# A change to a kernel

A Trainium2 kernel in Tile for eight cores. Each change is traced through the code before it is run; then its result is given, and at the end why.

## The inputs

From the reference program:

~~~python
D_MODEL = 2048
BATCH = 1
SEQ = 512
DEPTH = 2
N_MIXERS = 2
N_FOX = (DEPTH + 1) // 2
N_RWKV = DEPTH // 2
FOX_HEAD_DIM = 64
FOX_HEADS = D_MODEL // FOX_HEAD_DIM
Q_BLOCK = 128
RWKV_HEAD_DIM = 64
RWKV_HEADS = D_MODEL // RWKV_HEAD_DIM
DECAY_LORA = max(32, int(round(1.8 * math.sqrt(D_MODEL) / 32)) * 32)
ICLR_LORA = max(32, int(round(1.8 * math.sqrt(D_MODEL) / 32)) * 32)
VRES_LORA = max(32, int(round(1.3 * math.sqrt(D_MODEL) / 32)) * 32)
N_SHIFT_MIX = 6
NORM_EPS = 1e-6
LNX_EPS = 64e-5
kernel_name = "fox_rwkv7_interleaved_adaln_trunk"
_drawn_inputs = setup_float32
def setup_float32(seed: int = 0) -> dict:
    key = jax.random.key(0)
    ks = iter(jax.random.split(key, 40))
    D, H = D_MODEL, FOX_HEADS
    def nrm(shape, scale):
        return jax.random.normal(next(ks), shape, jnp.float32) * scale
    def uni(shape, lo, hi):
        return jax.random.uniform(next(ks), shape, jnp.float32, minval=lo, maxval=hi)
    return {
        "x": nrm((BATCH, SEQ, D), 1.0),
        "c": nrm((BATCH, D), 1.0),
        "norm_w": 1.0 + nrm((DEPTH, D), 0.02),
        "w_mod": nrm((DEPTH, D, 3 * D), D ** -0.5),
        "b_mod": nrm((DEPTH, 3 * D), 0.02),
        "fox_w_in": nrm((N_FOX, D, 4 * D + H), D ** -0.5),
        "fox_b_f": uni((N_FOX, H), 1.0, 4.0),
        "fox_q_norm_w": 1.0 + nrm((N_FOX, FOX_HEAD_DIM), 0.02),
        "fox_k_norm_w": 1.0 + nrm((N_FOX, FOX_HEAD_DIM), 0.02),
        "fox_w_out": nrm((N_FOX, D, D), D ** -0.5),
        "rwkv_mu": uni((N_RWKV, N_SHIFT_MIX, D), 0.0, 1.0),
        "rwkv_w_in": nrm((N_RWKV, 4, D, D), D ** -0.5),
        "rwkv_w0": uni((N_RWKV, D), -6.0, -1.0),
        "rwkv_w1": nrm((N_RWKV, D, DECAY_LORA), D ** -0.5),
        "rwkv_w2": nrm((N_RWKV, DECAY_LORA, D), 0.5 * DECAY_LORA ** -0.5),
        "rwkv_a0": nrm((N_RWKV, D), 0.1),
        "rwkv_a1": nrm((N_RWKV, D, ICLR_LORA), D ** -0.5),
        "rwkv_a2": nrm((N_RWKV, ICLR_LORA, D), 0.5 * ICLR_LORA ** -0.5),
        "rwkv_v0": nrm((N_RWKV, D), 0.1),
        "rwkv_v1": nrm((N_RWKV, D, VRES_LORA), D ** -0.5),
        "rwkv_v2": nrm((N_RWKV, VRES_LORA, D), 0.5 * VRES_LORA ** -0.5),
        "rwkv_k_k": 0.85 + nrm((N_RWKV, D), 0.02),
        "rwkv_k_a": 1.0 + nrm((N_RWKV, D), 0.02),
        "rwkv_r_k": nrm((N_RWKV, RWKV_HEADS, RWKV_HEAD_DIM), 0.1),
        "rwkv_lnx_w": 1.0 + nrm((N_RWKV, D), 0.02),
        "rwkv_lnx_b": nrm((N_RWKV, D), 0.02),
        "rwkv_w_out": nrm((N_RWKV, D, D), D ** -0.5),
    }
def setup_float32(seed=0):
    import zlib
    import numpy as np
    out = dict(_drawn_inputs(seed))
    spreads = {}
    factors = {'norm_w': 3.114,
     'fox_q_norm_w': 8.0,
     'fox_k_norm_w': 8.0,
     'rwkv_a0': 3.169,
     'rwkv_v0': 2.924,
     'rwkv_lnx_w': 40.631,
     'rwkv_lnx_b': 39.123,
     'rwkv_k_k': 4.902,
     'rwkv_k_a': 2.676}
    for name, (base, spread) in spreads.items():
        noise = np.random.default_rng([zlib.crc32(name.encode()), seed]).standard_normal(out[name].shape)
        drawn = base * np.exp(spread * noise) if base else spread * noise
        out[name] = __import__('jax').numpy.asarray(drawn.astype(out[name].dtype))
    for name, factor in factors.items():
        out[name] = (out[name] * factor).astype(out[name].dtype)
    return out
def setup_inputs():
    return {k: jnp.asarray(v).astype(jnp.bfloat16) for k, v in setup_float32(0).items()}
~~~

## The kernel

This version passes the check below. Parts that the changes do not touch are left out, as marked.

~~~python
import math
import numpy as np
import ml_dtypes
from concourse import mybir
import concourse.bass as bass
BF = mybir.dt.bfloat16
F32 = mybir.dt.float32
F16 = mybir.dt.float16
ALU = mybir.AluOpType
ACT = mybir.ActivationFunctionType
AX = mybir.AxisListType
RG = [list(range(8))]
C8 = ("core_a", "core_b", "hbm")
LNEXP = "natural_log_exp_and_others"
# ... lines 15 to 58 left out
    return np.concatenate(cols, axis=1).astype(ml_dtypes.bfloat16), off
def kernel(tc, ins, outs):
    nc = tc.nc
    V, A, G, T = nc.vector, nc.scalar, nc.gpsimd, nc.tensor
    tab_np, off = _const_table()
    NT = tab_np.shape[1]
    tab = nc.inline_tensor(tab_np, name="const_tab")
    out = outs[0][0]
    def exchange(dst, src, pattern, kind):
        with tc.collective(replica_groups=RG, shared_outs=[dst], sems=1) as cc:
            (r,) = cc.sems
            inc = cc.remote_dma_broadcast_einops(dst, src, remote_sem=r, **{kind: pattern})
            cc.wait_inc(r, inc, acquire=[dst])
    from contextlib import ExitStack
    with tc.sbuf_pool(name="k", bufs=1) as kp, tc.sbuf_pool(name="w", bufs=1) as wp, \
            tc.sbuf_pool(name="fox", bufs=2) as fx, tc.psum_pool(name="ps", bufs=1) as pp:
        es = ExitStack()
        ea = es.enter_context(tc.sbuf_pool(name="early", bufs=2, reuse_waits="tile"))
        def big(shape, dt=BF):
            return fx.tile(shape, dt, name="bigt", tag="A", bufs=6)
        def ps(X, shape=(128, 512), dt=F32, tag="w"):
# ... lines 80 to 120 stand in the diff
        V.memset(lxe[:], 64e-5)
        lnb = kp.tile([128, 1], F32, name="lnb")
        V.memset(lnb[:], 0.5 * math.log(2.0 ** 20))
        col = kp.tile([128, 76], F32, name="col")
        def cols(src, n, a):
            p = ps("B", (128, n), BF)
            T.transpose(p[:], src[:], idb[0:n, 0:n])
# ... lines 128 to 139 stand in the diff
            for k in range(16):
                T.matmul(pm[:, b:b + 1], lhsT=wm0[k // 8][:, k % 8, b * 128:(b + 1) * 128], rhs=cact[:, k:k + 1], start=(k == 0), stop=(k == 15))
        mod0 = kp.tile([128, 4], F32, name="mod0")
        V.tensor_tensor(out=mod0[:], in0=pm[:], in1=col[:, 32:36], op=ALU.add)
# ... lines 144 to 146 left out
        V.scalar_tensor_tensor(out=g0[:], in0=mall[:, :, 2:4], scalar=1.0, in1=col[:, 16:32].rearrange("p (r b) -> p r b", b=2), op0=ALU.add, op1=ALU.mult)
        V.tensor_copy(out=xs[1][0:1, 0, 0:1], in_=mod0[0:1, 0:1])
        V.tensor_copy(out=xs[1][0:1, 1, 0:1], in_=mod0[0:1, 0:1])
# ... lines 150 to 152 left out
        fw = []
        for j in range(2):
            fw.append(big([128, 16, 256]))
# ... lines 156 to 161 stand in the diff
        ld(out=wf[:], in_=fwv[:, :, bass.ds(pid * 4 + 8192, 4)])
        bft = kp.tile([1, 4], BF, name="bft")
        ld(out=bft[:], in_=ins["fox_b_f"][0:1, :])
# ... lines 165 to 167 left out
        for i, (l, m) in enumerate(((0, 2), (1, 0), (1, 1), (1, 2))):
            ld(out=rr[2 * i:2 * i + 2, :], in_=ch(ins["b_mod"][l][bass.ds(pid * 256 + m * 2048, 256)]))
        ld(out=rr[8:10, :], in_=ch(ins["norm_w"][1][bass.ds(pid * 256, 256)]))
        for i, n in enumerate(("rwkv_w0", "rwkv_a0", "rwkv_v0", "rwkv_k_k", "rwkv_k_a", "rwkv_r_k", "rwkv_lnx_w", "rwkv_lnx_b")):
# ... lines 172 to 178 stand in the diff
            ld(out=d[:], in_=wmv[l][:, :, bass.ds(pid * 256 + m * 2048, 256)])
            wmr.append(d)
        xo = ea.tile([128, 4, 256], BF, name="xo", bufs=1)
        ld(out=xo[:], in_=ins["x"][0].rearrange("(t p) d -> p t d", p=128)[:, :, bass.ds(pid * 256, 256)])
        wout0 = fx.tile([128, 16, 256], BF, name="wout0", bufs=1)
        ld(out=wout0[:], in_=ins["fox_w_out"][0].rearrange("(k p) n -> p k n", p=128))
        l1w = wp.tile([128, 2, 256], BF, name="l1w")
        for n, o, w in (("rwkv_w1", 0, 96), ("rwkv_a1", 96, 96), ("rwkv_v1", 192, 64)):
            ld(out=l1w[:, :, o:o + w], in_=ins[n][0].rearrange("(k p) n -> p k n", p=128))
        l2w = wp.tile([96, 3, 256], BF, name="l2w")
# ... lines 189 to 200 stand in the diff
            A.activation(out=dst, in_=t1[:], func=ACT.Exp, scale=-0.5)
        hT = ea.tile([128, 16, 512], F16, name="hT", bufs=1)
        junk = ea.tile([128, 1024], BF, name="junk", bufs=1)
        junk2 = ea.tile([128, 1024], BF, name="junk2", bufs=1)
        for hf in range(2):
# ... lines 206 to 216 left out
            for k2 in range(8):
                pt = ps("AB"[k2 % 2], (128, 2, 256))
# ... lines 219 to 230 left out
        def proj(X, lhs, rhs, m=128, tag="w"):
            p = ps(X, tag=tag)
            for k in range(16):
                T.matmul(p[0:m, :], lhsT=lhs(k), rhs=rhs(k), start=(k == 0), stop=(k == 15))
            return p
        qk = {}
        for j, nm in ((0, "q"), (1, "k")):
            dst = fx.tile([128, 2, 512], F16, name="qk" + nm, bufs=1)
# ... lines 239 to 241 left out
            for b in range(2):
# ... lines 243 to 245 left out
                pn = ps("B")
                T.matmul(pn[:], lhsT=cb("blk"), rhs=sq[:], start=True, stop=True)
                ln = ea.tile([128, 512], F32, name="ln")
# ... lines 249 to 257 left out
        pb = ps("B", (128, 1))
# ... lines 259 to 264 left out
        V.tensor_copy(out=bf_c[0:68, :], in_=pb[0:68, :])
        fab = ea.tile([68, 512], F32, name="fab", bufs=1)
        fmn = ea.tile([68, 512], F32, name="fmn", bufs=1)
        A.activation(out=fab[:], in_=pf[0:68, :], func=ACT.Abs, bias=bf_c[0:68, :])
        A.activation(out=fab[:], in_=fab[:], func=ACT.Exp, scale=-1.0)
        A.activation(out=fab[:], in_=fab[:], func=ACT.Ln, bias=1.0)
        V.tensor_scalar(out=fmn[:], in0=pf[0:68, :], scalar1=bf_c[0:68, :], scalar2=0.0, op0=ALU.add, op1=ALU.min)
        cum = ea.tile([68, 512], F32, name="cum", bufs=1)
        V.tensor_tensor_scan(out=cum[:], data0=fmn[:], data1=fab[:], initial=0.0, op0=ALU.add, op1=ALU.subtract)
        chi = ea.tile([68, 512], BF, name="chi", bufs=1)
        cmd = ea.tile([68, 512], BF, name="cmd", bufs=1)
        cr = fx.tile([68, 512], BF, name="cr", bufs=1)
        V.tensor_scalar(out=chi[:], in0=cum[:], scalar1=-1.0, scalar2=None, op0=ALU.mult)
        V.scalar_tensor_tensor(out=fmn[:], in0=cum[:], scalar=-1.0, in1=chi[:], op0=ALU.mult, op1=ALU.subtract)
        V.tensor_copy(out=cmd[:], in_=fmn[:])
        V.tensor_copy(out=cr[0:32, :], in_=chi[0:32, :])
        V.tensor_copy(out=cr[32:64, :], in_=cmd[32:64, :])
        V.tensor_tensor(out=cr[64:68, :], in0=fmn[64:68, :], in1=cmd[64:68, :], op=ALU.subtract)
        vT = kp.tile([128, 2, 512], BF, name="vT")
        vtok = fx.tile([128, 4, 256], BF, name="vtok", bufs=1)
        for b in range(2):
            p = proj("A", lambda k: fw[2][:, k, b * 128:(b + 1) * 128], lambda k: hT[:, k, :])
            A.activation(out=vT[:, b, :], in_=p[:], func=ACT.Copy)
            pt = ps("B", (128, 4, 128), BF)
# ... lines 289 to 370 stand in the diff
        HP = [slice(0, 64), slice(64, 128)]
        hlast = kp.tile([128, 2, 2], F16, name="hlast")
        V.memset(hlast[:], 0.0)
        S = kp.tile([128, 2, 64], F32, name="S")
# ... lines 375 to 377 left out
        state = {"Sb": Sb0}
        def f32t():
# ... lines 380 to 402 stand in the diff
            for t in range(2):
                for c in range(2):
                    T.matmul(pss[:, t:t + 1], lhsT=sqx[:, c, t * 128:(t + 1) * 128], rhs=ones[:, 0:1], start=(c == 0), stop=(c == 1))
            st1 = kp.tile([128, 2], F32, name="st1%d" % hf)
            V.tensor_copy(out=st1[:], in_=pss[:])
            sta = kp.tile([128, 8, 2], F32, name="sta%d" % hf)
            exchange(sta[:], st1[:], "R p f -> S p R f", "repeat")
# ... lines 410 to 418 stand in the diff
            for t in range(2):
                T.matmul(pr1[:, t * 128:(t + 1) * 128], lhsT=r1[:, t:t + 1].broadcast_to([128, 128]), rhs=idf[:], start=True, stop=True)
            hq = wk.tile([128, 2, 258], F16, name="hq", bufs=1)
            V.tensor_copy(out=hq[:, :, 0:2], in_=hlast[:])
            for c in range(2):
                V.tensor_tensor(out=gx[:, c, :], in0=gx[:, c, :], in1=pr1[:], op=ALU.mult)
                V.tensor_scalar(out=hq[:, c, 2:258], in0=gx[:, c, :], scalar1=modr[:, 2 + c:3 + c], scalar2=None, op0=ALU.add)
            if hf == 0:
                V.tensor_copy(out=hlast[:], in_=hq[:, :, 256:258])
# ... lines 428 to 434 stand in the diff
                return m
            def gather(i, m):
                g = big([128, 8, 2, 256], F16)
                exchange(g[:], m[:], "R p b t -> S p R b t", "repeat")
                d[i] = g
# ... lines 440 to 451 left out
            lora1(mixof(1), 0, 0, 96)
            lora1(mixof(4), 1, 96, 96)
            mv = mixof(3)
# ... lines 455 to 478 stand in the diff
                return p
            def lora2(idx, w):
                p = ps(X, (128, 2, 256))
                for b in range(2):
                    T.matmul(p[:, b, :], lhsT=l2w[0:w, idx, b * 128:(b + 1) * 128], rhs=d["hall"][0:w, :, idx, :], start=True, stop=True, skip_group_check=True)
                return p
            def blk(rhs):
                p = ps(X, (128, 2, 256))
                T.matmul(p[:].rearrange("p b t -> p (b t)"), lhsT=cb("blk"), rhs=rhs[:].rearrange("p b t -> p (b t)"), start=True, stop=True)
                return p
# ... lines 489 to 510 stand in the diff
            V.tensor_tensor(out=D[:, :, :, 0:64], in0=cs, in1=ref.broadcast_to([128, 2, 4, 64]), op=ALU.subtract)
            V.tensor_tensor(out=D[:, :, :, 64:65], in0=cum_[:, :, 1:257].rearrange("p b (c t) -> p b c t", t=64)[:, :, :, 63:64], in1=ref, op=ALU.subtract)
            A.activation(out=Ep[:], in_=D[:], func=ACT.Exp, scale=c1)
            A.activation(out=En[:], in_=D[:, :, :, 1:65], func=ACT.Exp, scale=-c1)
            fd = wk.tile([128, 2, 5], F32, name="fd", bufs=1)
            V.tensor_tensor(out=fd[:, :, 0:3], in0=cs[:, :, 1:4, 32], in1=cs[:, :, 0:3, 32], op=ALU.subtract)
# ... lines 517 to 523 stand in the diff
            for b in range(2):
                A.activation(out=kkr[:, b, :], in_=pk[:, b, :], func=ACT.Copy, scale=col[:, 64 + b:65 + b])
                A.activation(out=sq[:, b, :], in_=pk[:, b, :], func=ACT.Square, scale=col[:, 64 + b:65 + b])
                V.tensor_scalar(out=kf[:, b, :], in0=tha[:, b, :], scalar1=ka[:, b:b + 1], scalar2=ka[:, 2 + b:3 + b], op0=ALU.mult, op1=ALU.add)
            V.tensor_tensor(out=kpr[:], in0=pk[:], in1=kf[:], op=ALU.mult)
# ... lines 529 to 543 stand in the diff
                return wk.tile([128, 8, 64], dt, name=nm, bufs=bufs)
            def prod(lhs, rhs):
                p = ps(X, (128, 8, 64))
# ... lines 547 to 550 left out
            def fm(t):
                return lambda P, j: t[P, j // 4, (j % 4) * 64:(j % 4) * 64 + 64]
# ... lines 553 to 558 stand in the diff
            p = prod(fm(Am), fm(Bm))
            V.tensor_tensor(out=Lm[:], in0=p[:], in1=mb("ls"), op=ALU.mult)
            Lo = {l: wk.tile([128, 8, 64], BF, name="Lo", bufs=3) for l in (2, 4, 8, 16, 32)}
            V.tensor_tensor(out=Lo[2][:], in0=Lm[:], in1=mb("lv2"), op=ALU.mult)
            V.tensor_tensor(out=X_[:], in0=Lm[:], in1=mb("lv1"), op=ALU.mult)
# ... lines 564 to 569 stand in the diff
                A.activation(out=PT[:], in_=p[:], func=ACT.Copy)
                py_ = prod(cm(X_), cm(PT))
                px_ = prod(cm(PT), cm(X_)) if l < 32 else None
# ... lines 573 to 584 stand in the diff
            V.tensor_tensor(out=ce(BF_[:]), in0=ce(Bm[:]), in1=fb, op=ALU.mult)
            V.tensor_tensor(out=ce(KF_[:]), in0=ce(Km[:]), in1=fb, op=ALU.mult)
            for src, dst in ((BF_, Bk), (KF_, Kk), (vv, Vk)):
                p = prod(fm(src), lambda P, j: idq[P, :])
# ... lines 589 to 595 stand in the diff
                V.scalar_tensor_tensor(out=rk[:, b, :], in0=prr[:, b, :], scalar=col[:, 68 + b:69 + b], in1=kpr[:, b, :], op0=ALU.mult, op1=ALU.mult)
            p = blk(rk)
            V.tensor_tensor(out=bon[:], in0=p[:], in1=vv[:], op=ALU.mult)
            p = prod(fm(Bm), fm(Rm))
# ... lines 600 to 605 stand in the diff
                for b in range(2):
                    V.tensor_scalar(out=Sn[:, b, :], in0=S[:, b, :], scalar1=Ft[:, b, 4:5], scalar2=None, op0=ALU.mult)
                    V.tensor_scalar(out=S[:, b, :], in0=S[:, b, :], scalar1=Ft[:, b, 4:5], scalar2=None, op0=ALU.mult)
                Sb = Sn
            py = ps(X, (128, 2, 256), tag="y")
            for c in range(4):
# ... lines 612 to 631 left out
                    Sn = wk.tile([128, 2, 64], BF, name="Sb")
# ... lines 633 to 636 left out
                for b in range(2):
                    o = slice(c * 64, (c + 1) * 64)
                    for P in HP:
                        T.matmul(py[P, b, o], lhsT=Sb[P, b, :], rhs=Rm[P, b, o], start=True, stop=False, skip_group_check=True)
# ... lines 641 to 654 stand in the diff
            T.matmul(pc[:].rearrange("p b t -> p (b t)"), lhsT=cb("cen"), rhs=yb[:].rearrange("p b t -> p (b t)"), start=True, stop=True)
# ... lines 656 to 658 left out
            ln = f32t()
            A.activation(out=ln[:], in_=pvv[:], func=ACT.Ln, scale=1.0 / 64, bias=lxe[:])
            A.activation(out=ln[:], in_=ln[:], func=ACT.Exp, scale=-0.5)
            yg = t2("yg", bufs=1)
            for b in range(2):
                V.scalar_tensor_tensor(out=ln[:, b, :], in0=pc[:, b, :], scalar=col[:, 70 + b:71 + b], in1=ln[:, b, :], op0=ALU.mult, op1=ALU.mult)
                V.scalar_tensor_tensor(out=ln[:, b, :], in0=ln[:, b, :], scalar=col[:, 72 + b:73 + b], in1=bon[:, b, :], op0=ALU.add, op1=ALU.add)
# ... lines 666 to 675 stand in the diff
                    for b in range(2):
                        T.matmul(pf2[:], lhsT=ya[:, r, b, t * 128:(t + 1) * 128], rhs=wout1[:, r * 2 + b, :], start=(r == 0 and b == 0), stop=(r == 7 and b == 1))
                xo2 = wk.tile([128, 256], F32, name="xo2", bufs=1)
                V.tensor_tensor(out=xo2[:], in0=pf2[:], in1=grow[:], op=ALU.mult)
                x2 = wk.tile([128, 256], BF, name="x2")
                V.tensor_tensor(out=x2[:], in0=xo2[:], in1=d["x1k"][:, t, :], op=ALU.add)
                fa = big([128, 8, 256])
# ... lines 683 to 692 stand in the diff
~~~

## The check

Each version is built for the chip and then run in the instruction-level simulator with its race detector on. The run must end, and the outputs must be finite and agree with the reference within bounds. A version can fail by a data race, a semaphore race, a deadlock, NaN or inf, wrong values, a read of memory that it has not written, or a refusal by the build. The simulator fills memory that was never written with NaN and refuses most reads of bytes that still belong to an earlier tile. Tile gives a tile its slot at its first write; tiles of one tag take their slots in the order in which the code first writes them, while other ready work may be reordered; a deadlock over slots is found when the kernel is built.

## Change 1, to the kernel above

~~~diff
--- before.py
+++ after.py
@@ -80,41 +80,37 @@
             return pp.tile(list(shape), dt, name="pst", tag=tag + X, bufs={"w": 3, "y": 1}[tag])
         pid = nc.sync.partition_id()
         ld = nc.sync.dma_start
-        al = nc.scalar.dma_start
         ch = lambda a: a.rearrange("(k p) -> k p", p=128)
         rc = kp.tile([16, 128], BF, name="rc")
         ld(out=rc[:], in_=ch(ins["c"][0]))
         ctab = kp.tile([128, NT], BF, name="ctab")
         cb = lambda n: ctab[:, off[n][0]:off[n][1]]
-        al(out=ctab[:, 0:128], in_=tab[:, 0:128])
+        ld(out=ctab[:, 0:128], in_=tab[:, 0:128])
         rb = kp.tile([20, 128], BF, name="rb")
-        al(out=rb[0:16, :], in_=ch(ins["norm_w"][0]))
+        nc.scalar.preload_act_table_set(LNEXP)
         wmv = [ins["w_mod"][l].rearrange("(k p) n -> p k n", p=128) for l in range(2)]
         wm0 = [big([128, 8, 512]) for _ in range(2)]
         for half in range(2):
             for j in range(2):
                 ld(out=wm0[half][:, :, j * 256:(j + 1) * 256],
                    in_=wmv[0][:, half * 8:half * 8 + 8, bass.ds(pid * 256 + j * 2048, 256)])
+        for half in range(2):
             ld(out=rb[16 + half * 2:18 + half * 2, :], in_=ch(ins["b_mod"][0][bass.ds(pid * 256 + half * 2048, 256)]))
+        ld(out=rb[0:16, :], in_=ch(ins["norm_w"][0]))
         xs = [big([128, 2, 2048]) for _ in range(2)]
         xsrc = lambda t: ins["x"][0][t * 128:(t + 1) * 128, :]
         for t in range(2):
             ld(out=xs[0][:, t, :], in_=xsrc(t))
-        al(out=ctab[:, 128:NT], in_=tab[:, 128:NT])
         rr = kp.tile([40, 128], BF, name="rr")
-        for i, n in enumerate(("fox_q_norm_w", "fox_k_norm_w")):
-            for r in range(2):
-                al(out=rr[38 + i:39 + i, r * 64:r * 64 + 64], in_=ins[n][0:1, :])
-        al(out=rr[10:22, :], in_=ins["rwkv_mu"][0].rearrange("i (k p) -> (i k) p", p=128))
         idb = cb("id")
         idf = kp.tile([128, 128], F32, name="idf")
         V.tensor_copy(out=idf[:], in_=idb)
         idh = kp.tile([128, 128], F16, name="idh")
-        V.tensor_scalar(out=idh[:], in0=idb, scalar1=0.5, scalar2=None, op0=ALU.mult)
+        V.tensor_scalar(out=idh[:], in0=idb, scalar1=1.0, scalar2=None, op0=ALU.mult)
         ones = kp.tile([128, 128], BF, name="ones")
         G.memset(ones[:], 1.0)
-        onesc = kp.tile([128, 1], F32, name="onesc")
-        G.memset(onesc[:], 1.0)
+        zeroc = kp.tile([128, 1], F32, name="zeroc")
+        G.memset(zeroc[:], 0.0)
         eps_t = kp.tile([128, 1], F32, name="eps_t")
         V.memset(eps_t[:], 1e-6)
         lxe = kp.tile([128, 1], F32, name="lxe")
@@ -128,12 +124,12 @@
             V.tensor_copy(out=col[:, a:a + n], in_=p[:])
         cols(rc, 16, 0)
         th = kp.tile([128, 16], F32, name="thc")
-        A.activation(out=th[:], in_=col[:, 0:16], func=ACT.Tanh, scale=0.5)
         cact = kp.tile([128, 16], F16, name="cact")
-        ch2 = kp.tile([128, 16], F32, name="ch2")
-        V.tensor_scalar(out=ch2[:], in0=col[:, 0:16], scalar1=0.5, scalar2=None, op0=ALU.mult)
-        V.scalar_tensor_tensor(out=cact[:], in0=th[:], scalar=1.0, in1=ch2[:], op0=ALU.add, op1=ALU.mult)
-        nc.scalar.preload_act_table_set(LNEXP)
+        V.tensor_scalar(out=th[:], in0=col[:, 0:16], scalar1=-80.0, scalar2=None, op0=ALU.max)
+        A.activation(out=th[:], in_=th[:], func=ACT.Exp, scale=-1.0)
+        V.tensor_scalar(out=th[:], in0=th[:], scalar1=1.0, scalar2=None, op0=ALU.add)
+        V.reciprocal(out=th[:], in_=th[:])
+        V.tensor_tensor(out=cact[:], in0=th[:], in1=col[:, 0:16], op=ALU.mult)
         cols(rb, 20, 16)
         pm = ps("A", (128, 4))
         for b in range(4):
@@ -156,6 +152,12 @@
             if j == 0:
                 V.tensor_copy(out=fw[0][0:1, 0, 0:1], in_=mod0[0:1, 0:1])
                 V.tensor_copy(out=fw[0][0:1, 8, 0:1], in_=mod0[0:1, 0:1])
+            if j == 1:
+                ld(out=ctab[:, 128:NT], in_=tab[:, 128:NT])
+                for i, n in enumerate(("fox_q_norm_w", "fox_k_norm_w")):
+                    for r in range(2):
+                        ld(out=rr[38 + i:39 + i, r * 64:r * 64 + 64], in_=ins[n][0:1, :])
+                ld(out=rr[10:22, :], in_=ins["rwkv_mu"][0].rearrange("i (k p) -> (i k) p", p=128))
             for half in range(2):
                 ld(out=fw[j][:, half * 8:half * 8 + 8, :], in_=fwv[:, half * 8:half * 8 + 8, bass.ds(pid * 256 + j * 2048, 256)])
         wf = ea.tile([128, 16, 4], BF, name="wf", bufs=1)
@@ -172,7 +174,7 @@
             src = ins[n][0]
             if n == "rwkv_r_k":
                 src = src.rearrange("h n -> (h n)")
-            al(out=rr[22 + 2 * i:24 + 2 * i, :], in_=ch(src))
+            ld(out=rr[22 + 2 * i:24 + 2 * i, :], in_=ch(src))
         wmr = []
         for l, m in ((0, 2), (1, 0), (1, 1), (1, 2)):
             d = big([128, 16, 256])
@@ -189,12 +191,15 @@
         for i, (n, w) in enumerate((("rwkv_w2", 96), ("rwkv_a2", 96), ("rwkv_v2", 64))):
             ld(out=l2w[0:w, i, :], in_=ins[n][0])
         rwv = ins["rwkv_w_in"][0].rearrange("j (k p) n -> j p k n", p=128)
-        rw = {}
-        for j in (1, 2, 0, 3):
-            rw[j] = wp.tile([128, 16, 256], BF, name="rw%d" % j)
-            ld(out=rw[j][:], in_=rwv[j])
+        rw = {j: wp.tile([128, 16, 256], BF, name="rw%d" % j) for j in range(4)}
         wout1 = wp.tile([128, 16, 256], BF, name="wout1")
-        ld(out=wout1[:], in_=ins["rwkv_w_out"][0].rearrange("(k p) n -> p k n", p=128))
+        def late_loads(gate):
+            for j in (1, 2, 0, 3):
+                V.tensor_copy(out=rw[j][0:1, 0, 0:1], in_=gate)
+            V.tensor_copy(out=wout1[0:1, 0, 0:1], in_=gate)
+            for j in (1, 2, 0, 3):
+                ld(out=rw[j][:], in_=rwv[j])
+            ld(out=wout1[:], in_=ins["rwkv_w_out"][0].rearrange("(k p) n -> p k n", p=128))
         def rstd(dst, src, n, nm):
             t1 = kp.tile([128, n], F32, name=nm + "a")
             A.activation(out=t1[:], in_=src, func=ACT.Ln, scale=1.0 / 2048, bias=eps_t[:])
@@ -289,82 +294,148 @@
             for t in range(4):
                 T.transpose(pt[:, t, :], vT[:, b, t * 128:(t + 1) * 128], idb)
             V.tensor_copy(out=vtok[:, :, b * 128:(b + 1) * 128], in_=pt[:])
-        ogs = []
-        oall = []
-        def attention(hf):
-            po = ps("A", (128, 2, 256), tag="y")
-            for i in range(hf * 2, hf * 2 + 2):
-                for h in range(4):
-                    b, hp = h // 2, h % 2
-                    P = slice(hp * 64, hp * 64 + 64)
-                    nk = (i + 1) * 128
-                    s = ps("A")
-                    T.matmul(s[:, 0:nk], lhsT=cb("sel%d" % h)[0:68, :], rhs=cr[:, 0:nk], start=True, stop=False)
-                    T.matmul(s[:, nk - 128:nk], lhsT=idb, rhs=cb("caus"), start=False, stop=False)
-                    T.matmul(s[:, 0:nk], lhsT=qk["q"][P, b, i * 128:(i + 1) * 128], rhs=qk["k"][P, b, 0:nk], start=False, stop=True)
-                    nm = fx.tile([128, 1], F32, name="nm", bufs=4)
-                    V.tensor_reduce(out=nm[:], in_=s[:, 0:nk], axis=AX.X, op=ALU.max, negate=True)
-                    pr = fx.tile([128, 512], F16, name="pr", bufs=3)
-                    rsum = fx.tile([128, 1], F32, name="rsum", bufs=4)
-                    A.activation(out=pr[:, 0:nk], in_=s[:, 0:nk], func=ACT.Exp, bias=nm[:], accum_out=rsum[:])
-                    ri = fx.tile([128, 1], F32, name="ri", bufs=4)
-                    V.reciprocal(out=ri[:], in_=rsum[:])
-                    dgi = fx.tile([128, 128], F16, name="dgi", bufs=2)
-                    V.tensor_scalar(out=dgi[:], in0=idh[:], scalar1=ri[:], scalar2=None, op0=ALU.mult)
-                    pt = ps("A")
-                    for kb in range(i + 1):
-                        T.matmul(pt[:, kb * 128:(kb + 1) * 128], lhsT=pr[:, kb * 128:(kb + 1) * 128], rhs=dgi[:], start=True, stop=True)
-                    pT = fx.tile([128, 512], F16, name="pT", bufs=3)
-                    if h < 3:
-                        A.activation(out=pT[:, 0:nk], in_=pt[:, 0:nk], func=ACT.Copy)
-                    else:
-                        V.tensor_copy(out=pT[:, 0:nk], in_=pt[:, 0:nk])
-                    for kb in range(i + 1):
-                        T.matmul(po[P, b, (i % 2) * 128:(i % 2) * 128 + 128], lhsT=vtok[:, kb, h * 64:(h + 1) * 64], rhs=pT[:, kb * 128:(kb + 1) * 128], start=(kb == 0), stop=(kb == i), skip_group_check=True)
+        ogs, oall, pos = [], [], []
+        zs = fx.tile([128, 2, 512], BF, name="zs", bufs=1)
+        def sigmoid(zc):
+            A.activation(out=zc, in_=zc, func=ACT.Exp, scale=-1.0)
+            A.activation(out=zc, in_=zc, func=ACT.Ln, bias=1.0)
+            A.activation(out=zc, in_=zc, func=ACT.Exp, scale=-1.0)
+        def zfox(hf):
+            p = ps("B", (128, 2, 256), tag="y")
+            for b in range(2):
+                for k in range(16):
+                    T.matmul(p[:, b, :], lhsT=fw[3][:, k, b * 128:(b + 1) * 128], rhs=hT[:, k, hf * 256:(hf + 1) * 256], start=(k == 0), stop=(k == 15), skip_group_check=True)
+                    if k % 4 == 3:
+                        yield
+            tz = ea.tile([128, 2, 256], F32, name="ln")
+            V.tensor_scalar(out=tz[:], in0=p[:], scalar1=-80.0, scalar2=None, op0=ALU.max)
+            sigmoid(tz[:])
+            V.tensor_tensor(out=zs[:, :, hf * 256:(hf + 1) * 256], in0=tz[:], in1=p[:], op=ALU.mult)
+            yield
+        units = [(0, [0, 1, 2, 3]), (1, [0, 1]), (1, [2, 3])] + [(i, [h]) for i in (2, 3) for h in range(4)]
+        def score(u):
+            i, hs = units[u]
+            n, nk = len(hs), (i + 1) * 128
+            s = ps("A", (128, n, nk))
+            for j, h in enumerate(hs):
+                b, hp = h // 2, h % 2
+                P = slice(hp * 64, hp * 64 + 64)
+                T.matmul(s[:, j, :], lhsT=cb("sel%d" % h)[0:68, :], rhs=cr[:, 0:nk], start=True, stop=False, skip_group_check=True)
+                T.matmul(s[:, j, nk - 128:nk], lhsT=idb, rhs=cb("caus"), start=False, stop=False, skip_group_check=True)
+                T.matmul(s[:, j, :], lhsT=qk["q"][P, b, i * 128:(i + 1) * 128], rhs=qk["k"][P, b, 0:nk], start=False, stop=True, skip_group_check=True)
+            nm = fx.tile([128, n], F32, name="nm", bufs=3)
+            V.tensor_reduce(out=nm[:], in_=s[:], axis=AX.X, op=ALU.max, negate=True)
+            pr = fx.tile([128, n, nk], F16, name="pr", bufs=3)
+            rsum = fx.tile([128, n], F32, name="rsum", bufs=3)
+            for j in range(n):
+                A.activation(out=pr[:, j, :], in_=s[:, j, :], func=ACT.Exp, bias=nm[:, j:j + 1], accum_out=rsum[:, j:j + 1])
+            return pr, rsum
+        def trans(u, pr, rsum):
+            i, hs = units[u]
+            n, nk = len(hs), (i + 1) * 128
+            ri = fx.tile([128, n], F32, name="ri", bufs=3)
+            V.reciprocal(out=ri[:], in_=rsum[:])
+            dgi = fx.tile([128, n, 128], F16, name="dgi", bufs=2)
+            for j in range(n):
+                V.tensor_scalar(out=dgi[:, j, :], in0=idh[:], scalar1=ri[:, j:j + 1], scalar2=None, op0=ALU.mult)
+            pt = ps("A", (128, n, nk))
+            for j in range(n):
+                for kb in range(i + 1):
+                    T.matmul(pt[:, j, kb * 128:(kb + 1) * 128], lhsT=pr[:, j, kb * 128:(kb + 1) * 128], rhs=dgi[:, j, :], start=True, stop=True, skip_group_check=True)
+            pT = fx.tile([128, n, nk], F16, name="pT", bufs=2)
+            if u % 3 != 2:
+                A.activation(out=pT[:], in_=pt[:], func=ACT.Copy)
+            else:
+                V.tensor_copy(out=pT[:], in_=pt[:])
+            return pT
+        def pvmm(u, pT):
+            i, hs = units[u]
+            if i % 2 == 0 and hs[0] == 0:
+                pos.append(ps("A", (128, 2, 256), tag="y"))
+            for j, h in enumerate(hs):
+                b, hp = h // 2, h % 2
+                P = slice(hp * 64, hp * 64 + 64)
+                for kb in range(i + 1):
+                    T.matmul(pos[-1][P, b, (i % 2) * 128:(i % 2) * 128 + 128], lhsT=vtok[:, kb, h * 64:(h + 1) * 64], rhs=pT[:, j, kb * 128:(kb + 1) * 128], start=(kb == 0), stop=(kb == i), skip_group_check=True)
+        def finish_og(hf):
             og = fx.tile([128, 2, 256], BF, name="og", bufs=2)
-            V.tensor_tensor(out=og[:], in0=po[:], in1=zs[:, :, hf * 256:(hf + 1) * 256], op=ALU.mult)
-            ogs.append(og)
-        def gather_og(hf):
+            V.tensor_tensor(out=og[:], in0=pos[-1][:], in1=zs[:, :, hf * 256:(hf + 1) * 256], op=ALU.mult)
             oa = big([128, 8, 2, 256])
-            exchange(oa[:], ogs[hf][:], "R p b t -> S p R b t", "repeat")
+            exchange(oa[:], og[:], "R p b t -> S p R b t", "repeat")
             oall.append(oa)
-        zs = fx.tile([128, 2, 512], BF, name="zs", bufs=1)
-        for b in range(2):
-            p = proj("B", lambda k: fw[3][:, k, b * 128:(b + 1) * 128], lambda k: hT[:, k, :])
-            tz = ea.tile([128, 512], F32, name="tz")
-            A.activation(out=tz[:], in_=p[:], func=ACT.Tanh, scale=0.5)
-            V.scalar_tensor_tensor(out=zs[:, b, :], in0=tz[:], scalar=1.0, in1=p[:], op0=ALU.add, op1=ALU.mult)
-        attention(0)
-        gather_og(0)
-        prm = ps("B", (128, 8), tag="y")
-        for b in range(8):
-            for k in range(16):
-                T.matmul(prm[:, b:b + 1], lhsT=wmr[b // 2][:, k, (b % 2) * 128:(b % 2) * 128 + 128], rhs=cact[:, k:k + 1], start=(k == 0), stop=(k == 15))
+            return og
+        def attention():
+            sc = score(0)
+            tr = None
+            for u in range(len(units)):
+                nx = score(u + 1) if u + 1 < len(units) else None
+                pT = trans(u, *sc)
+                yield
+                if tr is not None:
+                    pvmm(u - 1, tr)
+                if u == 3:
+                    yield "half"
+                tr, sc = pT, nx
+            pvmm(len(units) - 1, tr)
+            yield "half"
+        def run(*gens):
+            gens = list(gens)
+            while gens:
+                for g in list(gens):
+                    try:
+                        next(g)
+                    except StopIteration:
+                        gens.remove(g)
         modr = kp.tile([128, 8], F32, name="modr")
-        V.tensor_tensor(out=modr[:], in0=prm[:], in1=col[:, 36:44], op=ALU.add)
         g1 = kp.tile([128, 2], F32, name="g1")
-        V.scalar_tensor_tensor(out=g1[:], in0=modr[:, 4:6], scalar=1.0, in1=col[:, 44:46], op0=ALU.add, op1=ALU.mult)
-        pg = ps("B", (128, 256))
-        for b in range(2):
-            T.matmul(pg[:, b * 128:(b + 1) * 128], lhsT=modr[:, 6 + b:7 + b].broadcast_to([128, 128]), rhs=idf[:], start=True, stop=True)
         grow = kp.tile([128, 256], F32, name="grow")
-        V.tensor_copy(out=grow[:], in_=pg[:])
         xoT = fx.tile([128, 2, 512], BF, name="xoT", bufs=1)
-        for b in range(2):
-            pt = ps("B", (128, 4, 128), BF)
-            for t in range(4):
-                T.transpose(pt[:, t, :], xo[:, t, b * 128:(b + 1) * 128], idb)
-            V.tensor_copy(out=xoT[:, b, :], in_=pt[:].rearrange("p t c -> p (t c)"))
-        hb = kp.tile([128, 6], F32, name="hb")
-        V.tensor_scalar(out=hb[:], in0=col[:, 58:64], scalar1=0.5, scalar2=None, op0=ALU.mult)
         ka = kp.tile([128, 4], F32, name="ka")
-        V.tensor_scalar(out=ka[:, 0:2], in0=col[:, 66:68], scalar1=0.5, scalar2=None, op0=ALU.mult)
-        V.tensor_scalar(out=ka[:, 2:4], in0=col[:, 66:68], scalar1=-0.5, scalar2=1.0, op0=ALU.mult, op1=ALU.add)
-        attention(1)
-        gather_og(1)
+        def modrest():
+            V.tensor_copy(out=ka[:, 0:2], in_=col[:, 66:68])
+            V.tensor_scalar(out=ka[:, 2:4], in0=col[:, 66:68], scalar1=-1.0, scalar2=1.0, op0=ALU.mult, op1=ALU.add)
+            for b in range(2):
+                pt = ps("B", (128, 4, 128), BF)
+                for t in range(4):
+                    T.transpose(pt[:, t, :], xo[:, t, b * 128:(b + 1) * 128], idb)
+                A.activation(out=xoT[:, b, :], in_=pt[:].rearrange("p t c -> p (t c)"), func=ACT.Copy)
+                yield
+            prm = ps("B", (128, 8))
+            for b in range(8):
+                for k in range(16):
+                    T.matmul(prm[:, b:b + 1], lhsT=wmr[b // 2][:, k, (b % 2) * 128:(b % 2) * 128 + 128], rhs=cact[:, k:k + 1], start=(k == 0), stop=(k == 15))
+                    if k == 15:
+                        yield
+            V.tensor_tensor(out=modr[:], in0=prm[:], in1=col[:, 36:44], op=ALU.add)
+            V.scalar_tensor_tensor(out=g1[:], in0=modr[:, 4:6], scalar=1.0, in1=col[:, 44:46], op0=ALU.add, op1=ALU.mult)
+            yield
+            pg = ps("B", (128, 256))
+            for b in range(2):
+                T.matmul(pg[:, b * 128:(b + 1) * 128], lhsT=modr[:, 6 + b:7 + b].broadcast_to([128, 128]), rhs=idf[:], start=True, stop=True)
+            A.activation(out=grow[:], in_=pg[:], func=ACT.Copy)
+            yield
+        ga = attention()
+        zg = zfox(0)
+        while True:
+            r = next(ga)
+            for _ in range(4):
+                next(zg, None)
+            if r == "half":
+                break
+        run(zg)
+        og0 = finish_og(0)
+        late_loads(og0[0:1, 0, 0:1])
+        fill = [zfox(1), modrest()]
+        for n in range(4):
+            next(ga)
+            for _ in range(5):
+                if fill and next(fill[0], "end") == "end":
+                    fill.pop(0)
+        for g in fill:
+            run(g)
         es.close()
         wk = es.enter_context(tc.sbuf_pool(name="rwk", bufs=2, reuse_waits="tile"))
-        c1 = -0.5 * math.exp(-0.5)
+        c1 = -math.exp(-0.5)
         ce = lambda a: a.rearrange("p b (c t) -> p b c t", t=64)
         mb = lambda n: cb(n).unsqueeze(1).broadcast_to([128, 8, 64])
         idq = cb("idc")
@@ -380,23 +451,19 @@
             return wk.tile([128, 2, 256], F32, name="f32t", bufs=4)
         def b16t():
             return wk.tile([128, 2, 256], BF, name="b16t", bufs=5)
+        mids = {}
         def mid(hf):
             X = "BA"[hf]
-            d = {}
+            d = mids[hf] = {}
             px = ps(X, (128, 2, 256), tag="y")
             for c in range(2):
                 for r in range(8):
                     for b in range(2):
                         T.matmul(px[:, c, :], lhsT=wout0[:, r * 2 + b, c * 128:(c + 1) * 128], rhs=oall[hf][:, r, b, :], start=(r == 0 and b == 0), stop=(r == 7 and b == 1), skip_group_check=True)
+            yield
             x1T = wk.tile([128, 2, 256], F32, name="x1T", bufs=1)
             for c in range(2):
                 V.scalar_tensor_tensor(out=x1T[:, c, :], in0=px[:, c, :], scalar=modr[:, c:c + 1], in1=xoT[:, c, hf * 256:(hf + 1) * 256], op0=ALU.mult, op1=ALU.add)
-            x1k = wk.tile([128, 2, 256], F32, name="x1k", bufs=2)
-            pt = ps(X, (128, 2, 256))
-            for c in range(2):
-                for t in range(2):
-                    T.transpose(pt[:, t, c * 128:(c + 1) * 128], x1T[:, c, t * 128:(t + 1) * 128], idf[:])
-            A.activation(out=x1k[:], in_=pt[:], func=ACT.Copy)
             sqx = b16t()
             A.activation(out=sqx[:], in_=x1T[:], func=ACT.Square)
             pss = ps(X, (128, 2))
@@ -410,9 +477,16 @@
             gx = f32t()
             for c in range(2):
                 A.activation(out=gx[:, c, :], in_=x1T[:, c, :], func=ACT.Copy, scale=g1[:, c:c + 1])
+            x1k = wk.tile([128, 2, 256], F32, name="x1k", bufs=2)
+            pt = ps(X, (128, 2, 256))
+            for c in range(2):
+                for t in range(2):
+                    T.transpose(pt[:, t, c * 128:(c + 1) * 128], x1T[:, c, t * 128:(t + 1) * 128], idf[:])
+            A.activation(out=x1k[:], in_=pt[:], func=ACT.Copy)
+            d["x1k"] = x1k
+            yield
             sts = kp.tile([128, 2], F32, name="sts%d" % hf)
             V.tensor_reduce(out=sts[:], in_=sta[:].rearrange("p r t -> p t r"), axis=AX.X, op=ALU.add)
-            nc.scalar.preload_act_table_set(LNEXP)
             r1 = kp.tile([128, 2], F32, name="r1%d" % hf)
             rstd(r1[:], sts[:], 2, "r1%d" % hf)
             pr1 = ps(X, (128, 256))
@@ -428,7 +502,7 @@
             xx = wk.tile([128, 2, 256], F16, name="xx", bufs=1)
             V.tensor_tensor(out=xx[:], in0=hq[:, :, 1:257], in1=hq[:, :, 2:258], op=ALU.subtract)
             def mixof(i):
-                m = wk.tile([128, 2, 256], F16, name="mix", bufs=3)
+                m = wk.tile([128, 2, 256], F16, name="mix", bufs=2)
                 for c in range(2):
                     V.tensor_scalar(out=m[:, c, :], in0=xx[:, c, :], scalar1=col[:, 46 + 2 * i + c:47 + 2 * i + c], scalar2=None, op0=ALU.mult)
                 V.tensor_tensor(out=m[:], in0=m[:], in1=hq[:, :, 2:258], op=ALU.add)
@@ -455,24 +529,32 @@
             lora1(mv, 2, 192, 64)
             lrec = wk.tile([96, 8, 3, 32], BF, name="lrec", bufs=1)
             exchange(lrec[:], lpart[:], "R p j (S t) -> S p R j t", "rearrange")
+            yield
             lsum = wk.tile([96, 3, 32], F32, name="lsum", bufs=1)
             V.tensor_reduce(out=lsum[:], in_=lrec[:].rearrange("p r j t -> p j t r"), axis=AX.X, op=ALU.add)
             lhid = wk.tile([96, 3, 32], BF, name="lhid", bufs=1)
-            A.activation(out=lhid[:, 0, :], in_=lsum[:, 0, :], func=ACT.Tanh)
+            lt = kp.tile([96, 32], F32, name="lt%d" % hf)
+            V.tensor_scalar(out=lt[:], in0=lsum[:, 0, :], scalar1=-40.0, scalar2=None, op0=ALU.max)
+            A.activation(out=lt[:], in_=lt[:], func=ACT.Exp, scale=-2.0)
+            V.tensor_scalar(out=lt[:], in0=lt[:], scalar1=1.0, scalar2=None, op0=ALU.add)
+            V.reciprocal(out=lt[:], in_=lt[:])
+            V.tensor_scalar(out=lhid[:, 0, :], in0=lt[:], scalar1=2.0, scalar2=-1.0, op0=ALU.mult, op1=ALU.add)
             V.tensor_copy(out=lhid[:, 1:3, :], in_=lsum[:, 1:3, :])
             hall = wk.tile([96, 8, 3, 32], BF, name="hall", bufs=2)
             exchange(hall[:], lhid[:], "R p j t -> S p R j t", "repeat")
+            d["hall"] = hall
             gather(3, mv)
             gather(0, mixof(0))
+            yield
             gather(5, mixof(5))
-            d["hall"], d["x1k"] = hall, x1k
-            return d
-        def rwkv(hf, d):
+            yield
+        def rwkv(hf):
             X = "BA"[hf]
+            d = mids[hf]
             def t2(nm, dt=BF, bufs=2):
                 return wk.tile([128, 2, 256], dt, name=nm, bufs=bufs)
             def projh(j, i):
-                p = ps(X, (128, 2, 256))
+                p = ps(X, (128, 2, 256), tag="y")
                 for b in range(2):
                     for k in range(16):
                         T.matmul(p[:, b, :], lhsT=rw[j][:, k, b * 128:(b + 1) * 128], rhs=d[i][:, k // 2, k % 2, :], start=(k == 0), stop=(k == 15), skip_group_check=True)
@@ -489,22 +571,24 @@
             Ep = wk.tile([128, 2, 4, 65], BF, name="Ep", bufs=2)
             En = wk.tile([128, 2, 4, 64], BF, name="En", bufs=1)
             Ft = kp.tile([128, 2, 5], F32, name="Ft%d" % hf)
-            tha = t2("tha", bufs=1)
             p = lora2(0, 96)
             tw = f32t()
             for b in range(2):
-                A.activation(out=tw[:, b, :], in_=p[:, b, :], func=ACT.Tanh, scale=0.5, bias=hb[:, b:b + 1])
+                V.tensor_scalar(out=tw[:, b, :], in0=p[:, b, :], scalar1=col[:, 58 + b:59 + b], scalar2=-80.0, op0=ALU.add, op1=ALU.max)
+            sigmoid(tw[:])
             p = lora2(1, 96)
-            for b in range(2):
-                A.activation(out=tha[:, b, :], in_=p[:, b, :], func=ACT.Tanh, scale=0.5, bias=hb[:, 2 + b:3 + b])
-            p = lora2(2, 64)
-            tv = f32t()
-            for b in range(2):
-                A.activation(out=tv[:, b, :], in_=p[:, b, :], func=ACT.Tanh, scale=0.5, bias=hb[:, 4 + b:5 + b])
+            tha = f32t()
+            for b in range(2):
+                V.tensor_scalar(out=tha[:, b, :], in0=p[:, b, :], scalar1=col[:, 60 + b:61 + b], scalar2=-80.0, op0=ALU.add, op1=ALU.max)
+            sigmoid(tha[:])
+            sa = t2("sa", bufs=1)
+            V.tensor_copy(out=sa[:], in_=tha[:])
+            tha = sa
+            yield
             cum_ = wk.tile([128, 2, 258], F32, name="cumS", bufs=1)
             V.memset(cum_[:, :, 0:1], 0.0)
             for b in range(2):
-                V.tensor_tensor_scan(out=cum_[:, b, 1:257], data0=onesc[:].broadcast_to([128, 256]), data1=tw[:, b, :], initial=0.0, op0=ALU.add, op1=ALU.add)
+                V.tensor_tensor_scan(out=cum_[:, b, 1:257], data0=zeroc[:].broadcast_to([128, 256]), data1=tw[:, b, :], initial=0.0, op0=ALU.add, op1=ALU.add)
             D = wk.tile([128, 2, 4, 65], F32, name="D", bufs=1)
             cs = cum_[:, :, 0:256].rearrange("p b (c t) -> p b c t", t=64)
             ref = cs[:, :, :, 32:33]
@@ -517,7 +601,9 @@
             V.tensor_copy(out=fd[:, :, 3:4], in_=D[:, :, 3, 64:65])
             V.tensor_copy(out=fd[:, :, 4:5], in_=cs[:, :, 0, 32:33])
             A.activation(out=Ft[:], in_=fd[:], func=ACT.Exp, scale=c1)
+            yield
             pk = projh(1, 2)
+            yield
             kkr, sq = b16t(), b16t()
             kkn, Am, Bm, Km, kpr = b16t(), t2("Am"), t2("Bm"), t2("Km"), t2("kpr")
             kf = b16t()
@@ -529,15 +615,13 @@
             pn = blk(sq)
             mx = f32t()
             V.tensor_scalar(out=mx[:], in0=pn[:], scalar1=1e-24, scalar2=None, op0=ALU.max)
-            nc.scalar.preload_act_table_set(LNEXP)
             A.activation(out=mx[:], in_=mx[:], func=ACT.Ln, scale=float(2.0 ** 20))
             rs = b16t()
             A.activation(out=rs[:], in_=mx[:], func=ACT.Exp, scale=-0.5, bias=lnb[:])
             V.tensor_tensor(out=kkn[:], in0=kkr[:], in1=rs[:], op=ALU.mult)
             V.tensor_tensor(out=ce(Am[:]), in0=ce(kkn[:]), in1=Ep[:, :, :, 0:64], op=ALU.mult)
             na = b16t()
-            V.tensor_scalar(out=na[:], in0=tha[:], scalar1=-0.5, scalar2=-0.5, op0=ALU.mult, op1=ALU.add)
-            V.tensor_tensor(out=na[:], in0=na[:], in1=kkn[:], op=ALU.mult)
+            V.scalar_tensor_tensor(out=na[:], in0=tha[:], scalar=-1.0, in1=kkn[:], op0=ALU.mult, op1=ALU.mult)
             V.tensor_tensor(out=ce(Bm[:]), in0=ce(na[:]), in1=En[:], op=ALU.mult)
             V.tensor_tensor(out=ce(Km[:]), in0=ce(kpr[:]), in1=En[:], op=ALU.mult)
             def m4(nm, dt=BF, bufs=2):
@@ -553,6 +637,7 @@
             def cm(t):
                 return lambda P, j: t[P, j, :]
             Lm, X_, Y, MT, QB, QK = m4("Lm", bufs=1), m4("X", bufs=1), m4("Y"), m4("MT"), m4("QB"), m4("QK")
+            yield
             p = prod(fm(Bm), fm(Am))
             V.tensor_tensor(out=Y[:], in0=p[:], in1=mb("lvt1"), op=ALU.mult)
             V.tensor_tensor(out=Y[:], in0=Y[:], in1=mb("idc"), op=ALU.add)
@@ -564,6 +649,7 @@
             V.tensor_tensor(out=X_[:], in0=X_[:], in1=mb("idc"), op=ALU.add)
             for l in (4, 8, 16, 32):
                 G.tensor_tensor(out=Lo[l][:], in0=Lm[:], in1=mb("lv%d" % l), op=ALU.mult)
+            yield
             for l in (2, 4, 8, 16, 32):
                 p = prod(cm(Lo[l]), cm(Y))
                 PT = m4("PT", bufs=1)
@@ -573,12 +659,21 @@
                 V.tensor_tensor(out=Y[:], in0=py_[:], in1=Y[:], op=ALU.add)
                 if px_ is not None:
                     V.tensor_tensor(out=X_[:], in0=px_[:], in1=X_[:], op=ALU.add)
+                yield
+            yield "levels"
             pv = projh(2, 3)
+            yield
+            p = lora2(2, 64)
+            tv = f32t()
+            for b in range(2):
+                V.tensor_scalar(out=tv[:, b, :], in0=p[:, b, :], scalar1=col[:, 62 + b:63 + b], scalar2=-80.0, op0=ALU.add, op1=ALU.max)
+            sigmoid(tv[:])
             vv = t2("vv")
             dd = f32t()
             V.tensor_tensor(out=dd[:], in0=vT[:, :, hf * 256:(hf + 1) * 256], in1=pv[:], op=ALU.subtract)
-            V.scalar_tensor_tensor(out=dd[:], in0=tv[:], scalar=1.0, in1=dd[:], op0=ALU.add, op1=ALU.mult)
-            V.scalar_tensor_tensor(out=vv[:], in0=dd[:], scalar=0.5, in1=pv[:], op0=ALU.mult, op1=ALU.add)
+            V.tensor_tensor(out=dd[:], in0=tv[:], in1=dd[:], op=ALU.mult)
+            V.tensor_tensor(out=vv[:], in0=dd[:], in1=pv[:], op=ALU.add)
+            yield
             BF_, KF_ = b16t(), b16t()
             Bk, Kk, Vk = m4("Bk"), m4("Kk"), m4("Vk")
             fb = Ft[:, :, 0:4].unsqueeze(3).broadcast_to([128, 2, 4, 64])
@@ -589,7 +684,9 @@
                 A.activation(out=dst[:], in_=p[:], func=ACT.Copy)
             p = prod(fm(Km), fm(Am))
             V.tensor_tensor(out=MT[:], in0=p[:], in1=mb("us"), op=ALU.mult)
+            yield
             prr = projh(0, 0)
+            yield
             Rm, bon, rk = t2("Rm"), t2("bon"), b16t()
             V.tensor_tensor(out=ce(Rm[:]), in0=ce(prr[:]), in1=Ep[:, :, :, 1:65], op=ALU.mult)
             for b in range(2):
@@ -600,6 +697,15 @@
             V.tensor_tensor(out=QB[:], in0=p[:], in1=mb("ui"), op=ALU.mult)
             p = prod(fm(Km), fm(Rm))
             V.tensor_tensor(out=QK[:], in0=p[:], in1=mb("ui"), op=ALU.mult)
+            yield
+            pz = projh(3, 5)
+            yield
+            zc = f32t()
+            V.tensor_scalar(out=zc[:], in0=pz[:], scalar1=-80.0, scalar2=None, op0=ALU.max)
+            sigmoid(zc[:])
+            zs1 = t2("zs1", bufs=1)
+            V.tensor_tensor(out=zs1[:], in0=zc[:], in1=pz[:], op=ALU.mult)
+            yield "chain"
             Sb = state["Sb"]
             if hf == 1:
                 Sn = wk.tile([128, 2, 64], BF, name="Sb")
@@ -641,14 +747,8 @@
                         T.matmul(py[P, b, o], lhsT=Vk[P, b * 4 + c, :], rhs=QK[P, b * 4 + c, :], start=False, stop=False, skip_group_check=True)
                         T.matmul(py[P, b, o], lhsT=Us[P, b, :], rhs=QB[P, b * 4 + c, :], start=False, stop=True, skip_group_check=True)
                 Sb = Sn
-            pz = projh(3, 5)
-            zc = f32t()
-            V.tensor_scalar(out=zc[:], in0=pz[:], scalar1=-80.0, scalar2=None, op0=ALU.max)
-            A.activation(out=zc[:], in_=zc[:], func=ACT.Exp, scale=-1.0)
-            A.activation(out=zc[:], in_=zc[:], func=ACT.Ln, bias=1.0)
-            A.activation(out=zc[:], in_=zc[:], func=ACT.Exp, scale=-1.0)
-            zs1 = t2("zs1", bufs=1)
-            V.tensor_tensor(out=zs1[:], in0=zc[:], in1=pz[:], op=ALU.mult)
+                yield
+            state["Sb"] = Sb
             yb = b16t()
             A.activation(out=yb[:], in_=py[:], func=ACT.Copy)
             pc = ps(X, (128, 2, 256))
@@ -666,10 +766,7 @@
             V.tensor_tensor(out=yg[:], in0=ln[:], in1=zs1[:], op=ALU.mult)
             ya = big([128, 8, 2, 256])
             exchange(ya[:], yg[:], "R p b t -> S p R b t", "repeat")
-            state["Sb"] = Sb
-            return ya
-        def final(hf, d, ya):
-            X = "BA"[hf]
+            yield "yg"
             for t in range(2):
                 pf2 = ps(X, (128, 256))
                 for r in range(8):
@@ -683,10 +780,41 @@
                 exchange(fa[:], x2[:], "R p f -> S p R f", "repeat")
                 row = (hf * 2 + t) * 128
                 nc.sync.dma_start(out=out[row:row + 128, :], in_=fa[:].rearrange("p r f -> p (r f)"))
-        d0 = mid(0)
-        d1 = mid(1)
-        ya0 = rwkv(0, d0)
-        ya1 = rwkv(1, d1)
-        final(0, d0, ya0)
-        final(1, d1, ya1)
+        def upto(g, tag):
+            while next(g) != tag:
+                pass
+        def mix(g, tag, h, htag):
+            a = b = False
+            while not (a and b):
+                if not a:
+                    a = next(g) == tag
+                if not b:
+                    b = next(h) == htag
+        m0, m1 = mid(0), mid(1)
+        next(m0)
+        for _ in range(2):
+            next(ga)
+        next(m0)
+        upto(ga, "half")
+        finish_og(1)
+        next(m0)
+        next(m0)
+        next(m1)
+        r0 = rwkv(0)
+        next(r0)
+        next(m1)
+        for _ in range(4):
+            next(r0)
+        next(m1)
+        next(m0)
+        next(r0)
+        next(m1)
+        next(m1)
+        upto(r0, "levels")
+        r1 = rwkv(1)
+        mix(r0, "chain", r1, "levels")
+        mix(r0, "yg", r1, "chain")
+        upto(r1, "yg")
+        run(r0)
+        run(r1)
         es.close()
~~~

### Trace

1. The diff, in order.
 - Setup loads: `al` (scalar queue) becomes `ld` (sync queue). `preload_act_table_set` moves to the front. `idh` is scaled 1.0 instead of 0.5. `onesc` becomes `zeroc`.
 - `cact`: the Tanh silu is replaced by Exp, +1, reciprocal and multiply in `th`.
 - The loads of the `ctab` remainder and part of `rr` move under `if j == 1`.
 - `rw` and `wout1` get `late_loads(gate)`.
 - Attention becomes the functions `score`, `trans` and `pvmm` and the generator `attention`. `zfox` and `modrest` are also generators, and `c1` is doubled.
 - `mid` becomes a generator with five yields. `mix` goes from `bufs=3` to 2, and Tanh is replaced in `lhid`.
 - `rwkv` becomes a generator: `projh` moves to tag `y`, sigmoids replace the tanhs, `pz` moves ahead of the chain, and `final` is folded in.
 - The driver at the end interleaves `m0`, `m1`, `r0`, `r1` and `ga`.

2. Algebra. Is every halved constant matched? `tw` was 1 + tanh(x/2) = 2·sigmoid with `c1` = -0.5e^-0.5. It is now sigmoid with -e^-0.5, and the scan adds `zeroc` instead of one. `ka` was 0.5k and 1-0.5k against tanh; it is now k and 1-k against sigmoid. `na` was -0.5·tanh-0.5 = -sigmoid, and is now `scalar=-1.0` times `tha`. `vv` loses both its +1 and its 0.5. `zs` loses a factor of two, and `idh` loses its half. `lhid` is 2/(1+e^-2x)-1, with a clamp at -40 giving e^80, which is finite in fp32. All of these agree.

3. Loads. `rr` rows 38, 39 and 10 to 21 are still written, now under `j == 1`. `rb` rows 0 to 15 come from `norm_w` and rows 16 to 19 from `b_mod`, both before `cols(rb, 20, 16)`. In `late_loads`, `V.tensor_copy(out=rw[j][0:1, 0, 0:1], in_=gate)` is overwritten by the full load, a tracked write after write. It runs after `finish_og(0)`, before any `projh`. This closes.

4. Attention. There are 11 units. For u=0, 1, 2 the generator yields once each. For u=3 it yields, runs `pvmm(2)`, then yields "half", so `pos[-1]` holds i=0 and 1 complete when `finish_og(0)` reads it. The four later `next(ga)` stop in u=4 to 7, the two in the driver in u=8 and 9, and `upto(ga, "half")` runs u=10, `pvmm(9)` and `pvmm(10)`. Score banks: 4·128, 2·256, 384 and 512 fp32 columns each fit 2 KiB, the bank size that the Trainium skill's PSUM page gives. Does a generator touch `ea` after `es.close()`? `zfox` and `modrest` are exhausted by then, and `attention` uses no tile of `ea`. No.

5. The `big` tag, 6 slots. `finish_og(0)` needs a slot when `fw[2]` is already spent. `oall[1]` comes after `zfox(1)` and `modrest` have ended, so `fw[3]` and `wmr` are free. The `mid` gathers then hold few slots at a time. No cycle shows here.

6. The driver against `mid`. The segments are: A to the yield after `px`; B to the one after `x1k`; C from `sts` through the `lrec` exchange; D from `lsum` through `gather(0, mixof(0))`; E, which is `gather(5, mixof(5))`. Lines 440 to 451 are left out, but the diff does not alter them, and `mid` was no generator before, so they add no yield. The calls run: m0 A; `ga` twice; m0 B; `upto(ga, "half")` and `finish_og(1)`; m0 C; m0 D; m1 A; r0 first; m1 B; r0 four times; **m1 C**; **m0 E**; r0; m1 D; m1 E.

7. Does m1 C disturb something m0 E still needs? In C: `hq = wk.tile([128, 2, 258], F16, name="hq", bufs=1)` and `xx = wk.tile([128, 2, 256], F16, name="xx", bufs=1)`. In E, `mixof(5)` reads `xx[:, c, :]` and `hq[:, :, 2:258]` through m0's closure, so it reads mid(0)'s tiles. With one slot, mid(1)'s `hq` cannot be first written until mid(0)'s last reader, in m0 E, is done. That reader stands later in the code.

8. Could the scheduler simply pull m0 E forward? Its inputs, `xx`, `hq` and `col`, are ready. But it first writes `m = wk.tile(..., name="mix", bufs=2)`, and tiles of one tag are first written in code order. In code order, m1 C's mixes come before m0 E's, among them `mixof(1)`, `mixof(4)` and `mv = mixof(3)`. Each of those reads mid(1)'s `xx`, computed from mid(1)'s `hq`.

9. The cycle, link by link. Mid(0)'s `mix` for index 5 waits for the first writes of mid(1)'s mixes. Those wait for mid(1)'s `xx` and `hq`. These wait for the single slots held by mid(0)'s `xx` and `hq`. Those slots are released only after mid(0)'s `mixof(5)`. Every link is printed, and none depends on timing or on the left-out lines. In the old text `mid(0)` ended before `mid(1)` began, so `gather(5, mixof(5))` preceded mid(1)'s `hq`; that order is what the interleaving removes.

10. Remaining places, briefly. `projh` on tag `y` with one slot: r0's `pk`, `pv`, `prr` and `pz` are each read before `py` takes the same tag, and m0's `px` is read in segment B. `zs1` and `sa` have one slot each; r0's readers come before r1's writes in the `mix` calls. The `b16t` ring under the r0/r1 interleaving cannot be fully counted because some lines are left out; nothing rests on it.

11. Weighing. The values, the loads and the attention order hold up. The slot cycle among `hq`, `xx` and `mix` is present on every schedule and would be met while the kernel is built, before any simulated access. The forecast is a deadlock over slots.

Verdict before the run: it deadlocks (chance of passing: 6 in 100).

### Result

The version deadlocked.

~~~text
concourse.bass_interp.DeadlockException: Deadlock detected!
Tile hq_1572 (needed by I-1573, InstTensorCopy from kernel.py::496) is waiting for a slot of tag 'hq' (without tag= or offset=, a tile's tag is its name) of pool 'rwk' (bufs=1); all of that tag's slots are held by hq_1271.
Tile pst_2120 (needed by I-2121, InstMatmult from kernel.py::560) is waiting for a slot of tag 'yB' of pool 'ps' (bufs=1); all of that tag's slots are held by pst_1924.
If the tiles on a line above must be live at the same time, raise bufs= for their tag or give some of them another tag.
Core 0, ins I-1579, InstTensorTensor from kernel.py::503 deadlocked waiting for instruction I-1575, InstTensorScalarPtr from kernel.py::499 to complete in instruction I-1579
Core 0, ins I-1579, InstTensorTensor from kernel.py::503 deadlocked waiting for instruction I-1577, InstTensorScalarPtr from kernel.py::499 to complete in instruction I-1579
Core 0, ins I-1579, InstTensorTensor from kernel.py::503 deadlocked waiting for instruction I-1573, InstTensorCopy from kernel.py::496 to complete in instruction I-1579
Core 0, ins I-1582, InstTensorScalarPtr from kernel.py::507 deadlocked waiting for instruction I-1579, InstTensorTensor from kernel.py::503 to complete in instruction I-1582
Core 0, ins I-1583, InstTensorScalarPtr from kernel.py::507 deadlocked waiting for instruction I-1579, InstTensorTensor from kernel.py::503 to complete in instruction I-1583
Core 0, ins I-1584, InstTensorTensor from kernel.py::508 deadlocked waiting for instruction I-1575, InstTensorScalarPtr from kernel.py::499 to complete in instruction I-1584
Core 0, ins I-1584, InstTensorTensor from kernel.py::508 deadlocked waiting for instruction I-1577, InstTensorScalarPtr from kernel.py::499 to complete in instruction I-1584
Core 0, ins I-1584, InstTensorTensor from kernel.py::508 deadlocked waiting for instruction I-1583, InstTensorScalarPtr from kernel.py::507 to complete in instruction I-1584
[cut]
~~~

## Trying a fix

Step 9 found it: line 496 is mid(1)'s hq_1572, kept out by mid(0)'s hq_1271; 503 is `xx`, 507 `mixof`. The yB wait, line 560, likely follows from stalled mid(1); the message is cut. The last mid(0) segment must precede mid(1)'s `hq`.

~~~diff
--- before.py
+++ after.py
@@ -806,6 +806,6 @@
         for _ in range(4):
             next(r0)
+        next(m0)
         next(m1)
-        next(m0)
         next(r0)
         next(m1)
~~~

With the two calls swapped, `mixof(5)` of mid(0) stands before every `hq`, `xx` and `mix` of mid(1), so both single slots free themselves. The printed gathers can need a seventh `big` slot for mid(1)'s last one; it only waits for `pv`, which needs nothing from it. The `f32t` and `b16t` rings close on the printed lines. Left-out lines and faults never reached by the first run, in values, remain the risk. Chance of passing: 80 in 100.

The patched version failed with a data race.

~~~text
concourse.bass_interp.WorkerRaceCondition: Worker process crashed during simulation: 1 (exit code 1), 2 (exit code 1), 3 (exit code 1), 4 (exit code 1), 5 (exit code 1), 6 (exit code 1), 7 (exit code 1), 8 (exit code 1)
Worker 1 raised bass_rust.PsumBankConflict: PSUM bank conflict (core 0): PE WRITE(pst_658) and the earlier PE WRITE(pst_658) both use PSUM bank 5, partitions 0-31, and nothing orders them: the earlier instruction is PE instruction #574 and engine PE is only synchronized with PE instructions through #528. PSUM collision: two Tensor Engine matmuls from different row tiles (stationary operands at SBUF partitions 0 and 64, tiling mode 64x128) write the same PSUM bank quadrant (partitions 0-127 and 0-127) without ordering. The PE array runs different row tiles of one tiling mode concurrently; on tr [cut]
[cut]
~~~

### A second try, on top of the first

The first fault is gone; it hid this one. Both writes go to pst_658 in bank 5, from SBUF partitions 0 and 64 in mode 64x128. Only `score` fits on the printed lines: `lhsT=qk["q"][P, ...]` has 64 rows and writes all 128 partitions. The old `attention` gave each head its own tile; `units` packs heads 0 to 3, and then 0 and 1 or 2 and 3, into one bank, so `hp` alternates. PE is synchronized only through #528, #574 is later, and Tile adds nothing beyond queue order. A repair must give each bank one row tile. Pairing heads 0, 2 and 1, 3 does so and keeps the packing. It makes four units for i below 2, so "half" must come at u == 4, after `pvmm(3)`. The message is cut.

~~~diff
--- before.py
+++ after.py
@@ -313,5 +313,5 @@
             V.tensor_tensor(out=zs[:, :, hf * 256:(hf + 1) * 256], in0=tz[:], in1=p[:], op=ALU.mult)
             yield
-        units = [(0, [0, 1, 2, 3]), (1, [0, 1]), (1, [2, 3])] + [(i, [h]) for i in (2, 3) for h in range(4)]
+        units = [(i, hs) for i in (0, 1) for hs in ([0, 2], [1, 3])] + [(i, [h]) for i in (2, 3) for h in range(4)]
         def score(u):
             i, hs = units[u]
@@ -374,5 +374,5 @@
                 if tr is not None:
                     pvmm(u - 1, tr)
-                if u == 3:
+                if u == 4:
                     yield "half"
                 tr, sc = pT, nx
~~~

Every score tile now takes its 64-row matmuls from one row tile. With 12 units, "half" at u == 4 leaves `pos[-1]` complete for `finish_og(0)`; four calls then reach u 5 to 8, two reach 9 and 10, and `upto` ends with `pvmm(11)`. Tiles only shrink or stay equal. `prod` and `py` pair each row tile with its own output partitions. Faults in the later interleaving, which this early race may have hidden, remain the risk. Chance of passing: 77 in 100.

The patched version passed the check.

The run bears out both patches together for the check; the swap alone got past the deadlock and met the race, the second patch was not run alone, and nothing ran on a chip. They cure both faults. The swap gives up that crossing of mid(0) and mid(1), the pairing the four-head unit. The first try's "must precede" is too strong: it is enough that `mixof(5)` does. So is the second's "must give each bank one row tile": row tiles that write different quadrants may share a bank, as those of `py` do. What that try says of `prod` rests on left-out lines. The first try's "printed gathers" hold six `big` slots; a seventh needs `d[2]`, whose gather is left out.

## Why change 1 failed

The deciding rule is the check's: tiles of one tag are first written in code order. Before the change, `d0 = mid(0)` finished before `d1 = mid(1)` began. For the second fault, the Trainium skill's PSUM page says that two TensorE writes from different row tiles of one tiling mode into one bank and quadrant collide; one score tile per head kept them apart.

On a chip. The build stops while the instructions are being ordered, so no program exists and nothing reaches a chip.

The trace in hindsight. Steps 7 to 9 decided the deadlock. Recounted for the failing version, the driver order in step 6, the five segments, the 11 units and the yields of step 4 are right.

The trace missed the second fault. Step 4 measured the packed score tiles against the bank size but did not ask which row tiles write the bank, and step 11 then let the attention pass on its order.

Step 10 did not foresee the `yB` wait, which is likely a consequence; the patched version leaves tag `y` alone and passes. Step 5's "few slots at a time" was wrong: the printed gathers of both `mid` instances, three each, can hold all six `big` slots.

To carry over. When straight-line stages become interleaved generators, check for each tag whose slots can all be held, the `bufs=1` ones first, whether a holder's last read lies after a yield across which another instance first writes that tag, and whether that read needs a slot of a tag the other instance writes earlier in code order. When outputs are packed into one PSUM bank, check also that matmuls from different row tiles of one tiling mode do not write the same quadrant with nothing but queue order between them.
